# A change to a kernel

A Trainium2 kernel in raw Bass. Each change is traced through the code before it is run; then its result is given, and at the end why.

## The inputs

From the reference program:

~~~python
D_MODEL = 2048
BATCH = 1
SEQ = 256
DEPTH = 1
HEAD_DIM = 128
N_MIX_HEADS = D_MODEL // HEAD_DIM
NSA_HEADS = N_MIX_HEADS // 2
NSA_KV_GROUPS = 2
NSA_HPG = NSA_HEADS // NSA_KV_GROUPS
NSA_CMP_STRIDE = 16
NSA_CMP_LEN = 2 * NSA_CMP_STRIDE
NSA_SEL_BLOCK = 64
NSA_TOPN = 16
NSA_WINDOW = 512
NSA_FORCE_BONUS = 1.0e4
MOBA_HEADS = N_MIX_HEADS - NSA_HEADS
MOBA_BLOCK = 256
MOBA_TOPK = 3
Q_BLK = 64
MEM_LEN = 256
XA_HEADS = 4
XA_DIM = 128
PEER_HEADS = 8
PEER_NKEYS = 128
PEER_NEXPERTS = PEER_NKEYS * PEER_NKEYS
PEER_QDIM = 256
PEER_TOPK = 16
PEER_TOK_BLK = 128
DN_ALPHA = (2 * DEPTH) ** 0.25
DN_BETA = (8 * DEPTH) ** -0.25
LN_EPS = 1e-5
NSA_Q_COLS = NSA_HEADS * HEAD_DIM
NSA_KV_COLS = NSA_KV_GROUPS * HEAD_DIM
NSA_GATE_COLS = NSA_HEADS * 3
MOBA_COLS = MOBA_HEADS * HEAD_DIM
IN_SPLITS = [NSA_Q_COLS] + [NSA_KV_COLS] * 6 + [NSA_GATE_COLS] + [MOBA_COLS] * 3
IN_COLS = sum(IN_SPLITS)
kernel_name = 'nsa_moba_peer_deepnorm_hybrid'
def setup_inputs(seed: int = 0) -> dict:
    key = jax.random.key(seed)
    ks = jax.random.split(key, 24)
    nrm = lambda k, shape, s: jax.random.normal(k, shape, jnp.float32) * s
    L = DEPTH
    return {
        'x': nrm(ks[0], (BATCH, SEQ, D_MODEL), 1.0),
        'mem': nrm(ks[1], (BATCH, MEM_LEN, D_MODEL), 1.0),
        'w_in': nrm(ks[2], (L, D_MODEL, IN_COLS), D_MODEL ** -0.5),
        'cmp_pe_k': nrm(ks[3], (L, NSA_CMP_LEN, HEAD_DIM), 0.1),
        'cmp_w1_k': nrm(ks[4], (L, NSA_CMP_LEN, HEAD_DIM, HEAD_DIM), (NSA_CMP_LEN * HEAD_DIM) ** -0.5),
        'cmp_w2_k': nrm(ks[5], (L, HEAD_DIM, HEAD_DIM), HEAD_DIM ** -0.5),
        'cmp_pe_v': nrm(ks[6], (L, NSA_CMP_LEN, HEAD_DIM), 0.1),
        'cmp_w1_v': nrm(ks[7], (L, NSA_CMP_LEN, HEAD_DIM, HEAD_DIM), (NSA_CMP_LEN * HEAD_DIM) ** -0.5),
        'cmp_w2_v': nrm(ks[8], (L, HEAD_DIM, HEAD_DIM), HEAD_DIM ** -0.5),
        'w_out': nrm(ks[9], (L, NSA_Q_COLS + MOBA_COLS, D_MODEL), DN_BETA * (NSA_Q_COLS + MOBA_COLS) ** -0.5),
        'ln1_g': 1.0 + nrm(ks[10], (L, D_MODEL), 0.01),
        'ln1_b': nrm(ks[11], (L, D_MODEL), 0.01),
        'xa_wq': nrm(ks[12], (L, D_MODEL, XA_HEADS * XA_DIM), D_MODEL ** -0.5),
        'xa_wkv': nrm(ks[13], (L, D_MODEL, 2 * XA_HEADS * XA_DIM), D_MODEL ** -0.5),
        'xa_wo': nrm(ks[14], (L, XA_HEADS * XA_DIM, D_MODEL), DN_BETA * (XA_HEADS * XA_DIM) ** -0.5),
        'ln2_g': 1.0 + nrm(ks[15], (L, D_MODEL), 0.01),
        'ln2_b': nrm(ks[16], (L, D_MODEL), 0.01),
        'peer_wq': nrm(ks[17], (L, D_MODEL, PEER_HEADS * PEER_QDIM), D_MODEL ** -0.5),
        'peer_subkeys': nrm(ks[18], (L, PEER_HEADS, 2, PEER_NKEYS, PEER_QDIM // 2), (PEER_QDIM // 2) ** -0.5),
        'peer_u': nrm(ks[19], (L, PEER_NEXPERTS, D_MODEL), D_MODEL ** -0.5),
        'peer_v': nrm(ks[20], (L, PEER_NEXPERTS, D_MODEL), DN_BETA),
        'ln3_g': 1.0 + nrm(ks[21], (L, D_MODEL), 0.01),
        'ln3_b': nrm(ks[22], (L, D_MODEL), 0.01),
    }
def setup_inputs(seed=0):
    import zlib
    import numpy as np
    out = dict(_drawn_inputs(seed))
    spreads = {}
    factors = {'cmp_pe_k': 7.832, 'ln3_g': 5.529, 'ln3_b': 5.651}
    for name, (base, spread) in spreads.items():
        noise = np.random.default_rng([zlib.crc32(name.encode()), seed]).standard_normal(out[name].shape)
        drawn = base * np.exp(spread * noise) if base else spread * noise
        out[name] = __import__('jax').numpy.asarray(drawn.astype(out[name].dtype))
    for name, factor in factors.items():
        out[name] = (out[name] * factor).astype(out[name].dtype)
    return out
~~~

## The kernel

This version passes the check below. Parts that the changes do not touch are left out, as marked.

~~~python
from contextlib import ExitStack
import concourse.bass as bass
from concourse import mybir
F32 = mybir.dt.float32
F32R = mybir.dt.float32r
U32 = mybir.dt.uint32
ALU = mybir.AluOpType
ACT = mybir.ActivationFunctionType
AX_X = mybir.AxisListType.X
P = 128
T = 256
TT = T // P
D = 2048
KO = D // P
NQ = D // 512
HD = 128
NSA_H, MOBA_H, GROUPS = 8, 8, 2
CMP_STRIDE, CMP_LEN = 16, 32
N_CMP = T // CMP_STRIDE - 1
XA_H = 4
PEER_H, NKEYS, TOPK = 8, 128, 16
SCALE = float(HD) ** -0.5
ALPHA = 2.0 ** 0.25
EPS = 1e-5
MASKED = -1.0e30
TAKEN = -3.0e38
SLOPES = [2.0 ** (-(i + 1) / 2.0) for i in range(16)]
S_KC = 0
S_W1K = 8
S_NQ = 10
S_W1V = 18
S_GATE = 20
S_V = 21
S_MQK = 33
S_WOUT = 49
S_XK = 65
S_XV = 69
S_XQ = 73
S_XO = 77
S_PQ = 81
EARLY_G = 5
S_U0 = 97
S_V0 = S_U0 + 8 * EARLY_G
S_PEER = S_V0 + 8 * EARLY_G
GROUPS_P = 16
LATE_G = GROUPS_P - EARLY_G
PER_G = 16
N_SLOTS = S_PEER + LATE_G * PER_G
N_EARLY = 8 * EARLY_G
R = 4
AHEAD = R - 1
RP = 8
RV = 4
RH = 3
RL = 5
U_SPLIT = 8
PER_S = U_SPLIT + 8
ND = 192
NS = T - ND
PAIRS = PEER_H * TOPK
GATHERS = PAIRS * NS // P
BUFS = 3
N_NQ, N_GATE, N_MQK, N_XK, N_XQ, N_PQ, N_U = 8, 16, 17, 33, 37, 41, 57
B_KS, B_KW, B_NQ, B_MQ = 0, 2, 4, 12
A_X = 4
A_MIX = A_X + 4
A_MEM = A_MIX + 4
A_H1 = A_MEM + 8
A_XO = A_H1 + XA_H
A_H2 = A_XO + 8
PLAIN = (S_W1K, S_W1K + 1, S_W1V, S_W1V + 1)
UNITS = 24
DEEP = 3
QUAD = 4
STAGE_T = 16
SQ = STAGE_T // QUAD
N_STAGE = ND // STAGE_T
QUADS = ND // QUAD
WHILE_LOADING = 4
CHOICE_S = 8 * EARLY_G - QUADS // 4 - WHILE_LOADING
GELU_G = 7
GELU_I = 7
H2_AT = 31
V_FIRST = 5
IN_EXP, IN_CHOICE = 3, 4
IN_G, IN_LOADING, IN_V0, IN_LATE = 15, 2, 20, 9
IN_LATE_U = 3
class Steps:
    def __init__(self, eng, sem):
        self.eng, self.sem, self.n = eng, sem, 0
    def done(self, ins):
        ins.then_inc(self.sem, 1)
        self.n += 1
    def settle(self):
        self.eng.wait_ge(self.sem, self.n)
def build(nc, a):
    with ExitStack() as ctx:
        def sb(name, shape, dt=F32, c=ctx):
            return c.enter_context(nc.sbuf_tensor(name, shape, dt))
        def sem(name):
            return ctx.enter_context(nc.semaphore(name))
        bank = [ctx.enter_context(nc.psum_tensor(f"bank{i}", [P, 512], F32)) for i in range(8)]
# ... lines 103 to 123 left out
        with ExitStack() as c0:
            CW = T + 16
            cmpT = sb("cmpT", [P, 4, CW], F32, c0)
# ... lines 127 to 158 left out
            gb = sb("gb", [P, 2, D], c=c1)
            mem_raw = sb("mem_raw", [P, KO, T], c=c1)
            xk = sb("xk", [P, XA_H, T], c=c1)
# ... lines 162 to 210 left out
        SQUARES = [P, PEER_H, TOPK, TOPK]
        def early_chunk(k):
            flat = early[:].rearrange("p c t -> p (c t)")
            return flat[:, k * ND:(k + 1) * ND]
        def raw_slot(n):
            if n < N_EARLY:
                return experts[:, n % RP, :], x_part[n % RP], n // RP + 1
            if n < 2 * N_EARLY:
                m = n - N_EARLY
                return experts[:, m % RV, :], x_part[m % RV], N_EARLY // RP + m // RV + 1
            k = n - 2 * N_EARLY
            if k % RL < RV:
                return experts[:, k % RL, :], x_part[k % RL], N_EARLY // RP + N_EARLY // RV + k // RL + 1
            return late_raw[:], late_part, k // RL + 1
        def split_slot(m):
            if m < N_EARLY:
                return N_EARLY + m
            g, i = (m - N_EARLY) // PER_S, (m - N_EARLY) % PER_S
            return 2 * N_EARLY + PER_G * g + (i if i < U_SPLIT else i + 8 - U_SPLIT)
        def split_u(g, i):
            return N_EARLY + PER_S * (g - EARLY_G) + i
        def split_v(g, i):
            return N_EARLY + PER_S * (g - EARLY_G) + U_SPLIT + i
        def plain_u(g, i):
            return N_EARLY + (8 - U_SPLIT) * (g - EARLY_G) + i - U_SPLIT
        def split(m):
            slot = split_b[:] if m % RH == 0 else split_a[:, m % RH - 1]
            return slot[:, 0, :], slot[:, 1, :]
# ... lines 239 to 344 left out
        gdram = nc.dram_tensor("gate_matrix", (P, N_STAGE, P, STAGE_T), F32, kind="Internal").ap()
# ... lines 346 to 390 left out
        def _(pool):
# ... lines 392 to 422 left out
            for k in range(2):
                if k:
                    pool.wait_ge(ln_ready, 8)
                for j, name in enumerate((f"ln{k + 1}_g", f"ln{k + 1}_b")):
                    pool.dma_start(gb[:, j, :], a[name].partition_broadcast(P)).then_inc(gb_landed, 16)
            pool.wait_ge(ln_ready, 16)
            pool.wait_ge(slots_done, S_PQ + 1)
# ... lines 430 to 455 left out
        def _(pe):
            PASSES = ((0, 0), (0, 1), (1, 0))
# ... lines 458 to 480 left out
            def row_slot(s, q, nq, outs, fresh=None):
# ... lines 482 to 485 left out
                for t in range(TT):
                    for j in range(4):
                        k = 4 * q + j
                        for n, (x, w) in enumerate(PASSES):
                            last = pe.matmul(outs[t][:, :], act[x][:, k, t * P:(t + 1) * P],
                                             ring[w][:, r, j * 512:(j + 1) * 512],
                                             start=(q == 0 and j == 0 and n == 0),
                                             stop=(q == nq - 1 and j == 3 and n == 2))
                last.then_inc(slots_done, 1)
            def pair(m):
                return bank[2 + 2 * (m % 2)], bank[3 + 2 * (m % 2)]
# ... lines 497 to 502 left out
            def compress(kv, l):
                half, j = l // 16, l % 16
                s = (S_W1K, S_W1V)[kv] + half
                if l == 0:
                    pe.wait_ge(blocks_ready, kv + 1)
                if j == 0:
                    pe.wait_ge(landed[s % R], 16 * (s // R + 1))
                last = pe.matmul(bank[6 + kv][:, 0:32], ring_raw[:, s % R, j * P:(j + 1) * P], blocks[:, l, :],
                                 start=(l == 0), stop=(l == CMP_LEN - 1))
                if j == 15:
                    last.then_inc(slots_done, 1)
# ... lines 514 to 553 left out
            def scores(u):
                qb, kb, _, _ = units[u]
                out = bank[4 + u % 2]
                pe.matmul(out[:, 0:P], qkT[:, qb, 0:P], qkT[:, kb, 0:P], start=True, stop=True)
                pe.matmul(out[:, P:384], qkT[:, qb, P:T], qkT[:, kb, :], start=True, stop=True).then_inc(s_ready, 1)
            def turn(u):
                pe.wait_ge(p_ready, 2 * (u + 1))
                if u >= 2:
                    pe.wait_ge(pt_out, u - 1)
                for i in range(3):
                    last = pe.transpose(bank[6 + u % 2][:, i * P:(i + 1) * P], z[:, u % DEEP, i * P:(i + 1) * P], ident[:])
                last.then_inc(pt_done, 1)
            def weigh(u):
                _, _, h, vcol = units[u]
                i, kind = u // 3, u % 3
                out = bank[3 if kind == 2 else 2]
                if i and kind == 0:
                    pe.wait_ge(head_out, 2 * i - 1)
                if i and kind == 2:
                    pe.wait_ge(head_out, 2 * i)
                if kind == 0:
# ... lines 575 to 581 left out
            def moba_blocks(upto):
                nonlocal done
                while done < min(upto, 2 * MOBA_H):
                    pe.wait_ge(tb_out, N_MQK + done - 1)
                    block_slot(S_MQK + done, N_MQK + done)
                    done += 1
# ... lines 588 to 607 left out
            for j in range(NQ):
                if j >= 2:
                    pe.wait_ge(dve_nb, 2 * (j - 1))
                for q in range(4):
                    row_slot(S_WOUT + 4 * j + q, q, 4, pair(3 + j), fresh=A_X + HEAD_QUARTERS.index(q) + 1 if j == 0 else None)
            for b in range(XA_H):
                pe.wait_ge(tb_out, N_XK + b - 1)
                block_slot(S_XK + b, N_XK + b, fresh=[A_MIX + 1 + q for q in range(4)] if b == 0 else None)
            pe.wait_ge(dve_nb, 6)
            def turn_residual(kq, banks, ready):
                pe.wait_ge(ln_ready, ready)
                for t in range(TT):
                    for i in range(4):
                        k = 4 * kq + i
                        last = pe.transpose(bank[banks[t]][:, i * P:(i + 1) * P], hres[:, t, k * P:(k + 1) * P], ident[:])
                    last.then_inc(ht_done, 1)
# ... lines 624 to 630 left out
            def turn_weights(h):
                pe.wait_ge(xp_ready, 2 * (h + 1))
                if h >= 2:
                    pe.wait_ge(xt_out, h - 1)
                for kb in range(2):
                    for t in range(TT):
                        c = kb * T + t * P
                        last = pe.transpose(bank[6 + h % 2][:, c:c + P], xp[:, h, t * T + kb * P:t * T + kb * P + P], ident[:])
                last.then_inc(xt_done, 1)
            def cross_scores(h):
                pe.wait_ge(tb_out, N_XQ + h + 1)
                for t in range(TT):
                    last = pe.matmul(bank[2 + h][:, t * T:(t + 1) * T], xq[:, h, t * P:(t + 1) * P], xk[:, h, :],
                                     start=True, stop=True)
                last.then_inc(xs_ready, 1)
            for b in range(XA_H):
                pe.wait_ge(tb_out, N_XQ + b - 1)
                block_slot(S_XQ + b, N_XQ + b, fresh=[A_MEM + 2 * (q + 1) for q in range(4)] if b == 0 else None)
# ... lines 649 to 652 left out
            turn_weights(0)
            cross_scores(XA_H - 1)
            for h in range(XA_H):
                if h + 1 < XA_H:
                    turn_weights(h + 1)
                pe.wait_ge(xt_out, h + 1)
# ... lines 659 to 665 left out
            for t in range(TT):
                for j in range(NQ):
# ... lines 668 to 670 left out
                    for i in range(4):
                        for n, (x, w) in enumerate(PASSES):
                            last = pe.matmul(bank[XO_BANKS[t][j]][:, :], act[x][:, i, t * P:(t + 1) * P],
                                             ring[w][:, r, i * 512:(i + 1) * 512], start=(i == 0 and n == 0),
                                             stop=(i == 3 and n == 2))
                    last.then_inc(slots_done if t else xo_first, 1)
            for t in range(TT):
# ... lines 678 to 696 left out
            def early_slot(k, tiles=(0, KO)):
                if tiles[0] == 0:
                    pe.wait_ge(tb_out, N_U + k - 1)
                    pe.wait_ge(x_part[k % RP], 16 * (k // RP + 1))
                for ko in range(*tiles):
                    last = pe.matmul(bank[(N_U + k) % 2][:, 0:ND], experts[:, k % RP, ko * P:(ko + 1) * P], h2T[:, ko, :],
                                     start=(ko == 0), stop=(ko == KO - 1))
                if tiles[1] == KO:
                    last.then_inc(u_done, 1)
# ... lines 706 to 725 left out
            def split_products(c, hi, lo, whole, j, first, final, fresh=False):
                rest = bank[C_BANK + j]
                pe.matmul(whole[:, :], w_split[:, c, 0:P], hi, start=first, stop=False, skip_group_check=True)
                pe.matmul(whole[:, :], w_split[:, c, ND:ND + P], hi, start=False, stop=False, skip_group_check=True)
                pe.matmul(rest[:, :], w_split[:, c, ND + P:ND + 2 * P], hi, start=fresh, stop=False, skip_group_check=True)
                pe.matmul(whole[:, :], w_split[:, c, 0:P], lo, start=False, stop=final, skip_group_check=True)
                return pe.matmul(rest[0:ND - P, :], w_split[:, c, P:ND], lo, start=False, stop=final, skip_group_check=True)
            def rest_products(c, hi, lo, j):
                rest = bank[C_BANK + j]
                pe.matmul(rest[:, :], w_split[:, c, ND + P:ND + 2 * P], hi, start=False, stop=False, skip_group_check=True)
                return pe.matmul(rest[0:ND - P, :], w_split[:, c, P:ND], lo, start=False, stop=(c == 7), skip_group_check=True)
            def whole_products(c, hi, lo, whole, first, final):
                pe.matmul(whole[:, :], w_split[:, c, 0:P], hi, start=first, stop=False, skip_group_check=True)
                pe.matmul(whole[:, :], w_split[:, c, ND:ND + P], hi, start=False, stop=False, skip_group_check=True)
                return pe.matmul(whole[:, :], w_split[:, c, 0:P], lo, start=False, stop=final, skip_group_check=True)
            pe.wait_ge(idx_out, 2)
            for c in range(N_EARLY):
# ... lines 743 to 746 left out
                for j in V0_LAST if final else V0_FIRST:
                    if c == 0 and j == 0:
                        pe.wait_ge(g_out, QUADS)
                    if c == 0 and j == 2:
                        pe.wait_ge(tb_out, N_U + N_EARLY)
                    cols = slice(j * 512, (j + 1) * 512)
                    last = split_products(c % 8, hi[:, cols], lo[:, cols], bank[V0_BANKS[j]], j, c == 0, final, c == 0)
                    if final and j != V0_LAST[-1]:
                        last.then_inc(v_bank, 1)
                last.then_inc(split_used, 1)
            def folded(j):
                pe.wait_ge(c_out, j + 1)
                if j >= 2:
                    pe.wait_ge(dve_nb, 16 + j - 1)
                cols = slice(j * 512, (j + 1) * 512)
                pe.matmul(bank[j % 2][:, :], fold[:, NS:NS + P], hrow[:, cols], start=True, stop=False)
                pe.matmul(bank[j % 2][:, :], fold[:, 0:P], accC[:, cols], start=False, stop=True).then_inc(back_ready, 1)
            def bank_free(g, i):
                if i < U_SPLIT:
                    pe.wait_ge(sum_out, U_SPLIT * (g - EARLY_G) + i + 1)
                else:
                    pe.wait_ge(tb_out, N_U + plain_u(g, i) + 1)
            for g in range(EARLY_G, GROUPS_P):
# ... lines 770 to 797 left out
                for j in range(NQ):
                    pe.wait_ge(v_out, 4 + max(0, NQ * (g - EARLY_G) + j - 1))
                    if g == GROUPS_P - 1 and j == NQ - 1:
                        break
                    for half in range(2):
# ... lines 803 to 811 left out
                        last.then_inc(split_used, 1)
                    if g == GROUPS_P - 1 and 0 < j < NQ - 1:
                        if j == 1:
                            pe.wait_ge(row_used, 2 * GATHERS)
# ... lines 816 to 831 left out
        def _(act):
            st = Steps(act, act_step)
            def high(s, lap=None):
                r, laps = s % R, 16 * (s // R + 1)
                act.wait_ge(landed[r], laps if lap is None else lap * (16 // R) + laps)
                if s == S_PQ:
                    act.copy(pq_first[:, 0], ring_raw[:, r, :]).then_inc(hi_ready, 1)
                    return
                if lap is not None:
                    act.wait_ge(slots_done, lap + (s - AHEAD))
                elif s >= R:
                    act.wait_ge(slots_done, s - AHEAD)
                n = 1 if s in PLAIN else 2048
                act.copy(ring_hi[:, r, 0:n], ring_raw[:, r, 0:n]).then_inc(hi_ready, 1)
            def deviation(n, t=slice(0, TT)):
                act.wait_ge(var_ready, n)
                act.activation(rstd[:, t], rstd[:, t], ACT.Sqrt).then_inc(rstd_ready, 1)
            def rows_out(s, m, dst):
                act.wait_ge(slots_done, s + 1)
                for t in range(TT):
                    act.copy(dst(t), bank[2 + 2 * (m % 2) + t][:, :]).then_inc(act_nb, 1)
            def block_cross(s, n, scale=None):
                act.wait_ge(slots_done, s + 1)
                if n >= 2:
                    act.wait_ge(tb_out, n - 1)
                if scale is None:
                    ins = act.copy(bcross[:, n % 2, :], bank[n % 2][:, T:2 * T])
                else:
                    ins = act.mul(bcross[:, n % 2, :], bank[n % 2][:, T:2 * T], scale)
                ins.then_inc(block_half, 1)
# ... lines 862 to 876 left out
            def hidden(kv):
                act.wait_ge(slots_done, (S_W1K, S_W1V)[kv] + 2)
                act.activation(hidT[:, kv, :], bank[6 + kv][:, 0:32], ACT.Gelu_apprx_tanh).then_inc(hid_ready, 1)
# ... lines 880 to 892 left out
            for s in range(S_V, S_MQK):
# ... lines 894 to 902 left out
                if (s - S_V) % 4 == 3:
                    m = (s - S_V) // 4
                    rows_out(s, m, lambda t: vN[:, t, 512 * m:512 * (m + 1)])
            for b in range(2):
                act.wait_ge(vc_psum, b + 1)
# ... lines 908 to 911 left out
            def exponentials(u):
                act.wait_ge(nm_ready, u + 1)
                for t, (c0, c1) in enumerate(((0, P), (P, 384))):
                    act.activation(z[:, u % DEEP, c0:c1], z[:, u % DEEP, c0:c1], ACT.Exp, bias=nm[:, u % DEEP, t:t + 1],
                                   accum_out=rs[:, u % DEEP, t:t + 1]).then_inc(e_done, 1)
            def turned_out(u):
                act.wait_ge(pt_done, u + 1)
                if u >= 2:
                    act.wait_ge(pv_done, u - 1)
                act.copy(pT[:, u % 2, :], bank[6 + u % 2][:, 0:384]).then_inc(pt_out, 1)
            def out_of_bank(u):
                h, i, kind = units[u][2], u // 3, u % 3
                if kind:
                    act.wait_ge(pv_done, u + 1)
                    act.copy(heads[:, h, :], bank[3 if kind == 2 else 2][:, 0:T]).then_inc(head_out, 1)
            done = 0
            def moba_blocks(upto):
                nonlocal done
                while done < min(upto, 2 * MOBA_H):
                    high(S_MQK + done + AHEAD)
                    block_cross(S_MQK + done, N_MQK + done, SCALE if done % 2 == 0 else None)
                    done += 1
# ... lines 934 to 950 left out
            for k in HEAD_QUARTERS[2:]:
                q = slice(4 * k, 4 * k + 4)
                act.wait_ge(head_out, 16)
                act.copy(actT_hi[:, q, :], heads[:, q, :]).then_inc(act_hi, 1)
            for s in range(S_WOUT, S_XK):
                high(s + AHEAD)
                if s >= S_XK - 4:
                    k = s - (S_XK - 4)
                    q = slice(4 * k, 4 * k + 4)
                    act.wait_ge(mem_landed, 16)
                    act.wait_ge(slots_done, s + 1)
                    act.copy(actT_hi[:, q, :], mem_raw[:, q, :]).then_inc(act_hi, 1)
            high(S_XK + AHEAD)
            deviation(1)
            for b in range(XA_H):
                if b:
                    high(S_XK + b + AHEAD)
                block_cross(S_XK + b, N_XK + b)
            def residual_high(kq, first):
                for t in range(TT):
                    act.wait_ge(ht_done, first + 2 * kq + t + 1)
                    act.copy(actT_hi[:, 4 * kq:4 * kq + 4, t * P:(t + 1) * P],
                             bank[HT_BANKS[kq % 2][t]][:].rearrange("p (k t) -> p k t", k=4)).then_inc(act_hi, 1)
            for q in range(4):
                high(S_XV + q + AHEAD)
                act.wait_ge(slots_done, S_XV + q + 1)
                residual_high(q, 0)
            rows_out(S_XV + 3, 7, lambda t: xv[:, t, :])
            def cross_exp(h):
                act.wait_ge(xm_ready, h + 1)
                for t in range(TT):
                    act.activation(xp[:, h, t * T:(t + 1) * T], bank[2 + h][:, t * T:(t + 1) * T], ACT.Exp,
                                   bias=xm[:, h, t:t + 1], scale=SCALE, accum_out=xr[:, h, t:t + 1]).then_inc(xe_done, 1)
            for b in range(XA_H):
                high(S_XQ + b + AHEAD)
                block_cross(S_XQ + b, N_XQ + b)
                if b >= 2:
                    cross_exp(b - 2)
            def weights_out(h):
                act.wait_ge(xt_done, h + 1)
                if h >= 2:
                    act.wait_ge(xo_done, h - 1)
                act.copy(xpT[:, h % 2, :], bank[6 + h % 2][:, :]).then_inc(xt_out, 1)
            cross_exp(2)
            weights_out(0)
            cross_exp(3)
            for h in range(1, XA_H + 1):
                if h < XA_H:
                    weights_out(h)
                if h:
# ... lines 1001 to 1007 left out
            def turned_high(t, q):
                n = (P, ND - P)[t]
                act.wait_ge(ht_done, 8 + 4 * t + q + 1)
                turned = bank[XO_BANKS[t][q]][:].rearrange("p (k t) -> p k t", k=4)
                act.copy(actT_hi[:, 4 * q:4 * q + 4, t * P:(t + 1) * P], turned).then_inc(act_hi, 1)
                act.copy(h2T[:, 4 * q:4 * q + 4, t * P:t * P + n], turned[:, :, 0:n]).then_inc(h2_ready, 1)
# ... lines 1014 to 1021 left out
            for b in range(16):
                if b and b + AHEAD < 16:
                    high(S_PQ + b + AHEAD)
                block_cross(S_PQ + b, N_PQ + b)
# ... lines 1026 to 1028 left out
            def early_activation(k):
                act.wait_ge(u_done, k + 1)
                act.activation(early_chunk(k), bank[(N_U + k) % 2][:, 0:ND], ACT.Gelu_apprx_tanh).then_inc(tb_out, 1)
# ... lines 1032 to 1042 left out
            for n in range(QUADS):
                sn, q4 = n // SQ, n % SQ
                b = sn % 2
                if q4 == 0 and sn >= 2:
                    act.wait_ge(stage_out[b], 16 * (sn // 2))
                act.wait_ge(g_mm, n + 1)
# ... lines 1049 to 1055 left out
            def load_gates(q):
                if q >= 2:
                    act.wait_ge(wt_ready, 8 * (q - 1))
                act.dma_start(gbuf[:, q % 2], gdram[:, :, 8 * q:8 * q + 8, :]).then_inc(g_landed[q % 2], 16)
            def split_high(m):
                tile, landing, count = raw_slot(split_slot(m))
                act.wait_ge(landing, 16 * count)
                if m >= RH:
                    act.wait_ge(split_used, m - RH + 1)
                elif m:
                    act.wait_ge(u_done, N_EARLY - 4 + 2 * m)
                act.copy(split(m)[0], tile).then_inc(split_hi, 1)
            def w_high(c):
                act.wait_ge(wt_ready, c + 1)
                if c >= 8:
                    act.wait_ge(split_used, c - 7 if c < N_EARLY else split_u(c // 8, 0))
                act.copy(w_split[:, c % 8, 2 * ND:2 * ND + NS], wt[:, c % 2, P:ND])
                act.copy(w_split[:, c % 8, 0:ND], wt[:, c % 2, :]).then_inc(w_hi, 1)
                if c % 8 == 7 and c // 8 + 2 < GROUPS_P:
                    load_gates(c // 8 + 2)
            early_activation(N_EARLY - WHILE_LOADING)
# ... lines 1077 to 1097 left out
            for g in range(EARLY_G, GROUPS_P):
# ... lines 1099 to 1109 left out
                for i in range(8):
                    if i + RH < 8 or g < GROUPS_P - 1:
                        split_high(split_v(g, i + RH))
                    if g == GELU_G and i == GELU_I:
                        act.wait_ge(row_used, GATHERS)
                        act.activation(wpair[:], apair[:], ACT.Gelu_apprx_tanh).then_inc(wpair_gelu, 1)
                    if g == GROUPS_P - 1 and i % 2:
                        if i < 7:
                            act.wait_ge(split_used, split_v(g, i) + 1)
                        else:
                            act.wait_ge(rest_done, 1)
                        act.copy(accC[:, i // 2 * 512:(i // 2 + 1) * 512], bank[C_BANK + i // 2][:, :]).then_inc(c_out, 1)
            deviation(4, slice(1, 2))
            deviation(5, slice(0, 1))
        @block.vector
        def _(dve):
            st = Steps(dve, dve_step)
            def low(s, lap=None):
                r = s % R
                dve.wait_ge(hi_ready, s + 1 if lap is None else lap + (s + 1))
                if s == S_PQ:
                    part((pq_first[:, 0], pq_first[:, 1]), ring_raw[:, r, :]).then_inc(lo_ready, 1)
                    return
                n = 1 if s in PLAIN else 2048
                dve.tensor_tensor(ring_lo[:, r, 0:n], ring_raw[:, r, 0:n], ring_hi[:, r, 0:n].bitcast(F32),
                                  ALU.subtract).then_inc(lo_ready, 1)
            def block_sum(n, dst, scale=1.0):
                dve.wait_ge(block_half, n + 1)
                dve.scalar_tensor_tensor(out=dst, in0=bank[n % 2][:, 0:T], scalar=scale, in1=bcross[:, n % 2, :], op0=ALU.mult,
                                         op1=ALU.add).then_inc(tb_out, 1)
            def part(ap, src):
                return dve.tensor_tensor(ap[1], src, ap[0].bitcast(F32), ALU.subtract)
            for k in range(4):
                q = slice(4 * k, 4 * k + 4)
                dve.wait_ge(act_hi, k + 1)
                part((actT_hi[:, q, :], actT_lo[:, q, :]), act_raw[:, q, :]).then_inc(act_lo, 1)
                c = slice(512 * k, 512 * k + 512)
                for r in range(2):
                    if k < 3:
                        dve.wait_ge(first_hi, 2 * k + r + 1)
                    else:
                        dve.wait_ge(hi_ready, r + 1)
                    part((ring_hi[:, r, c], ring_lo[:, r, c]), ring_raw[:, r, c]).then_inc(first_lo if k < 3 else lo_ready, 1)
            for s in range(2, AHEAD):
                low(s)
            dve.wait_ge(act_lo, A_X)
            st.done(dve.memset(cmpT[:, :, T:], 0.0))
            for s in range(4):
                low(s + AHEAD)
                block_sum(s, cmpT[:, s, 0:T])
            def blocks_sum(kv):
                dve.wait_ge(const_landed, 32)
                for g in range(GROUPS):
                    src = cmpT[:, 2 * kv + g, 0:CW]
                    windows = bass.AP(src.tensor, src.offset, [src.ap[0], [1, CMP_LEN], [CMP_STRIDE, 16]])
                    ins = dve.tensor_tensor(blocks[:, :, 16 * g:16 * g + 16], windows,
                                            pe_raw[:, kv, :].unsqueeze(2).broadcast_to([P, CMP_LEN, 16]), ALU.add)
                    st.done(ins)
                st.settle()
                dve.sem_inc(blocks_ready, 1)
            dve.wait_ge(tb_out, 4)
            st.settle()
            blocks_sum(0)
            for s in range(4, S_W1K):
                low(s + AHEAD)
                block_sum(s, qkT[:, s - 4, :])
            for s in range(S_W1K, S_NQ):
                low(s + AHEAD)
            dve.wait_ge(slots_done, S_W1K + 2)
            blocks_sum(1)
            for s in range(S_NQ, S_GATE):
                low(s + AHEAD)
                if s < S_W1V:
                    block_sum(N_NQ + s - S_NQ, qkT[:, B_NQ + s - S_NQ, :], SCALE)
            dve.wait_ge(hid_ready, 2)
            st.done(dve.memset(hid_m[:], 0.0))
            st.settle()
            for h in range(NSA_H):
                g = h // (NSA_H // GROUPS)
                ins = dve.tensor_copy(hid_m[:, h, 16 * h:16 * h + N_CMP], hidT[:, 1, 16 * g:16 * g + N_CMP])
            ins.then_inc(hidm_ready, 1)
            for s in range(S_GATE, S_V + 5):
                low(s + AHEAD)
                if s == S_GATE:
                    block_sum(N_GATE, gateT[:])
            dve.wait_ge(gate_exp, 1)
            gflat = gates[:].rearrange("p t h b -> p (t h b)")
            st.done(dve.tensor_scalar(gflat, gflat, 1.0, None, ALU.add))
            st.settle()
            st.done(dve.reciprocal(gflat, gflat))
            dve.wait_ge(sc_psum, 1)
            dve.wait_ge(consts, NSA_H)
            st.done(dve.tensor_tensor(zc[:].rearrange("p t h n -> p (t h n)"), bank[6][:, 0:256],
                                      distc[:].rearrange("p t h n -> p (t h n)"), ALU.add))
            st.settle()
            th = lambda ap: ap[:].rearrange("p t h -> p (t h)")
            thn = lambda ap: ap[:].rearrange("p t h n -> p (t h) n")
            wide = lambda ap: th(ap).unsqueeze(2).broadcast_to([P, TT * NSA_H, 16])
            st.done(dve.tensor_reduce(th(mc), thn(zc), AX_X, ALU.max))
            st.settle()
            dve.tensor_tensor(thn(zc), thn(zc), wide(mc), ALU.subtract).then_inc(zc_ready, 1)
            low(S_V + 5 + AHEAD)
            dve.wait_ge(ec_ready, 1)
            st.done(dve.tensor_tensor(thn(pc), thn(pc), thn(maskc), ALU.mult))
# ... lines 1214 to 1225 left out
            for s in range(S_V + 6, S_MQK):
                low(s + AHEAD)
            units = causal_units()
            def biased(u):
                h = units[u][2]
                slope = SLOPES[2 * h] if h < NSA_H else SLOPES[2 * (h - NSA_H) + 1]
                dve.wait_ge(s_ready, u + 1)
                if u >= DEEP:
                    dve.wait_ge(pt_done, u - DEEP + 1)
                dve.scalar_tensor_tensor(out=z[:, u % DEEP, :], in0=dist[:], scalar=slope, in1=bank[4 + u % 2][:, 0:384],
                                         op0=ALU.mult, op1=ALU.add).then_inc(z_done, 1)
                dve.wait_ge(z_done, u + 1)
                for t, (c0, c1) in enumerate(((0, P), (P, 384))):
                    ins = dve.tensor_reduce(nm[:, u % DEEP, t:t + 1], z[:, u % DEEP, c0:c1], AX_X, ALU.max, negate=True)
                ins.then_inc(nm_ready, 1)
            def normed(u):
                h = units[u][2]
                dve.wait_ge(e_done, 2 * (u + 1))
                if u >= DEEP:
                    dve.wait_ge(p_ready, 2 * (u - DEEP + 1))
                ins = dve.reciprocal(rr[:, u % DEEP, :], rs[:, u % DEEP, :])
                if h < NSA_H:
                    st.done(ins)
                    st.settle()
                    ins = dve.tensor_tensor(rr[:, u % DEEP, :], rr[:, u % DEEP, :], gates[:, :, h, 1 + u % 3], ALU.mult)
                ins.then_inc(r_ready, 1)
            done = 0
            def moba_blocks(upto):
                nonlocal done
                while done < min(upto, 2 * MOBA_H):
                    low(S_MQK + done + AHEAD)
                    block_sum(N_MQK + done, qkT[:, B_MQ + done, :], SCALE if done % 2 == 0 else 1.0)
                    done += 1
            moba_blocks(2)
            biased(0)
            biased(1)
            normed(0)
            for u in range(UNITS):
                if u + 2 < UNITS:
                    biased(u + 2)
                if u + 1 < UNITS:
                    normed(u + 1)
                moba_blocks(3 + (2 * u + 2) // 3)
            def add_rows(s, bank0, j, scale, nb, stat):
                for t in range(TT):
                    h = hres[:, t, j * 512:(j + 1) * 512]
                    dve.scalar_tensor_tensor(out=h, in0=h, scalar=scale, in1=bank[bank0 + t][:, :], op0=ALU.mult,
                                             op1=ALU.add).then_inc(dve_nb, 1)
                if stat:
                    dve.wait_ge(dve_nb, nb)
                    for t in range(TT):
                        st.done(dve.bn_stats(stats[:, t, j, :], hres[:, t, j * 512:(j + 1) * 512]))
            def norm(gains, n, meanwhile=()):
                spare = list(meanwhile)
                st.settle()
                for t in range(TT):
                    st.done(dve.bn_aggr(mv2[:, t, :], stats[:, t].rearrange("p j c -> p (j c)")))
                st.settle()
                st.done(dve.tensor_scalar(rstd[:], mv2[:, :, 1], EPS, None, ALU.add))
                st.settle()
                dve.reciprocal(rstd[:], rstd[:]).then_inc(var_ready, 1)
                if spare:
                    spare.pop(0)()
                dve.wait_ge(gb_landed, 32 * n)
                turn = n if n == 1 else n + 1
                for j in range(NQ + 1):
                    if j == 1:
                        dve.wait_ge(rstd_ready, turn)
                    marked = st.n
                    if j < NQ:
                        c = slice(j * 512, (j + 1) * 512)
                        for t in range(TT):
                            st.done(dve.scalar_tensor_tensor(out=hres[:, t, c], in0=hres[:, t, c], scalar=mv2[:, t, 0:1],
                                                             in1=gains[:, 0, c], op0=ALU.subtract, op1=ALU.mult))
                    if j:
                        c = slice((j - 1) * 512, j * 512)
                        dve.wait_ge(dve_step, marked)
                        for t in range(TT):
                            dve.scalar_tensor_tensor(out=hres[:, t, c], in0=hres[:, t, c], scalar=rstd[:, t:t + 1],
                                                     in1=gains[:, 1, c], op0=ALU.mult, op1=ALU.add).then_inc(ln_ready, 1)
                    if spare and j == 2:
                        spare.pop(0)()
            def add_folded(j):
                h = hres[:, 1, j * 512:(j + 1) * 512]
                dve.wait_ge(back_ready, j + 1)
                dve.scalar_tensor_tensor(out=h, in0=h, scalar=ALPHA, in1=bank[j % 2][:, :], op0=ALU.mult,
                                         op1=ALU.add).then_inc(dve_nb, 1)
                dve.wait_ge(dve_nb, 16 + j + 1)
                st.done(dve.bn_stats(stats[:, 1, j, :], h))
            def residual_low(kq, hi_first):
                for t in range(TT):
                    dve.wait_ge(act_hi, hi_first + 2 * kq + t + 1)
                    sl = (slice(None), slice(4 * kq, 4 * kq + 4), slice(t * P, (t + 1) * P))
                    part((actT_hi[sl], actT_lo[sl]),
                         bank[HT_BANKS[kq % 2][t]][:].rearrange("p (k t) -> p k t", k=4)).then_inc(act_lo, 1)
            for n, k in enumerate(HEAD_QUARTERS):
                q = slice(4 * k, 4 * k + 4)
                dve.wait_ge(act_hi, A_X + n + 1)
                part((actT_hi[:, q, :], actT_lo[:, q, :]), heads[:, q, :]).then_inc(act_lo, 1)
            for j in range(NQ):
                for q in range(4):
                    s = S_WOUT + 4 * j + q
                    low(s + AHEAD)
                    if j == NQ - 1:
                        k = slice(4 * q, 4 * q + 4)
                        dve.wait_ge(act_hi, A_MIX + q + 1)
                        part((actT_hi[:, k, :], actT_lo[:, k, :]), mem_raw[:, k, :]).then_inc(act_lo, 1)
                dve.wait_ge(slots_done, s + 1)
                dve.wait_ge(res_landed, 16)
                add_rows(s, 2 + 2 * ((3 + j) % 2), j, ALPHA, 2 * (j + 1), True)
            def first_blocks():
                low(S_XK + 1 + AHEAD)
                block_sum(N_XK, xk[:, 0, :])
            norm(gb, 1, [lambda: low(S_XK + AHEAD), first_blocks])
            for b in range(2, XA_H):
                low(S_XK + b + AHEAD)
                block_sum(N_XK + b - 1, xk[:, b - 1, :])
            for q in range(4):
                low(S_XV + q + AHEAD)
                if q == 0:
                    block_sum(N_XK + XA_H - 1, xk[:, XA_H - 1, :])
                residual_low(q, A_MEM)
            def cross_max(h):
                dve.wait_ge(xs_ready, h + 1)
                st.done(dve.tensor_reduce(xm[:, h, :], bank[2 + h][:].rearrange("p (t k) -> p t k", t=TT), AX_X, ALU.max))
                st.settle()
                dve.tensor_scalar(xm[:, h, :], xm[:, h, :], -SCALE, None, ALU.mult).then_inc(xm_ready, 1)
            for b in range(XA_H):
                low(S_XQ + b + AHEAD)
                block_sum(N_XQ + b, xq[:, b, :])
                if b >= 2:
                    cross_max(b - 2)
            def cross_norm(h):
                dve.wait_ge(xe_done, 2 * (h + 1))
                st.done(dve.reciprocal(xr[:, h, :], xr[:, h, :]))
                st.settle()
                for t in range(TT):
                    dve.tensor_scalar(xp[:, h, t * T:(t + 1) * T], xp[:, h, t * T:(t + 1) * T], xr[:, h, t:t + 1], None,
                                      ALU.mult).then_inc(xp_ready, 1)
            cross_norm(0)
            cross_max(2)
            cross_norm(1)
            cross_max(3)
            for h in range(2, XA_H):
                cross_norm(h)
            for h in range(XA_H):
                dve.wait_ge(act_hi, A_H1 + h + 1)
                part((actT_hi[:, h, :], actT_lo[:, h, :]), bank[h % 2][:, 0:T]).then_inc(act_lo, 1)
            def add_half(t, j):
                dve.wait_ge(slots_done if t else xo_first, S_XO + j + 1 if t else j + 1)
                h = hres[:, t, j * 512:(j + 1) * 512]
                dve.scalar_tensor_tensor(out=h, in0=h, scalar=ALPHA, in1=bank[XO_BANKS[t][j]][:, :], op0=ALU.mult,
                                         op1=ALU.add).then_inc(dve_nb, 1)
                dve.wait_ge(dve_nb, 8 + 4 * t + j + 1)
                st.done(dve.bn_stats(stats[:, t, j, :], h))
            def half_variance(t):
                st.settle()
                st.done(dve.bn_aggr(mv2[:, t, :], stats[:, t].rearrange("p j c -> p (j c)")))
                st.settle()
                st.done(dve.tensor_scalar(rstd[:, t:t + 1], mv2[:, t, 1:2], EPS, None, ALU.add))
                st.settle()
                dve.reciprocal(rstd[:, t:t + 1], rstd[:, t:t + 1]).then_inc(var_ready, 1)
            def centred(t, j, gains):
                h = hres[:, t, j * 512:(j + 1) * 512]
                st.done(dve.scalar_tensor_tensor(out=h, in0=h, scalar=mv2[:, t, 0:1], in1=gains[:, 0, j * 512:(j + 1) * 512],
                                                 op0=ALU.subtract, op1=ALU.mult))
                return st.n
            def scaled(t, j, gains, mark, turn):
                h = hres[:, t, j * 512:(j + 1) * 512]
                dve.wait_ge(dve_step, mark)
                dve.wait_ge(rstd_ready, turn)
                dve.scalar_tensor_tensor(out=h, in0=h, scalar=rstd[:, t:t + 1], in1=gains[:, 1, j * 512:(j + 1) * 512],
                                         op0=ALU.mult, op1=ALU.add).then_inc(ln_ready, 1)
            def half_low(t, q):
                dve.wait_ge(act_hi, A_XO + 4 * t + q + 1)
                dve.wait_ge(h2_ready, 4 * t + q + 1)
                sl = (slice(None), slice(4 * q, 4 * q + 4), slice(t * P, (t + 1) * P))
                part((actT_hi[sl], actT_lo[sl]),
                     bank[XO_BANKS[t][q]][:].rearrange("p (k t) -> p k t", k=4)).then_inc(act_lo, 1)
            low(S_XO + 3)
            add_half(0, 0)
            low(S_PQ)
            for j in range(1, NQ):
                add_half(0, j)
            half_variance(0)
            add_half(1, 0)
            dve.wait_ge(gb_landed, 64)
            marks = [centred(0, j, gb) for j in range(2)]
            for j in range(NQ):
                scaled(0, j, gb, marks[j], 2)
                if j + 2 < NQ:
                    marks.append(centred(0, j + 2, gb))
            for j in range(1, NQ):
                add_half(1, j)
            half_variance(1)
            half_low(0, 0)
            half_low(0, 1)
            marks = [centred(1, j, gb) for j in range(2)]
            scaled(1, 0, gb, marks[0], 3)
            half_low(0, 2)
            scaled(1, 1, gb, marks[1], 3)
            marks.append(centred(1, 2, gb))
            half_low(1, 0)
            scaled(1, 2, gb, marks[2], 3)
            marks.append(centred(1, 3, gb))
            half_low(1, 1)
            scaled(1, 3, gb, marks[3], 3)
            half_low(0, 3)
            half_low(1, 2)
            half_low(1, 3)
            for b in range(1, R):
                low(S_PQ + b)
            for b in range(16):
                block_sum(N_PQ + b, pq[:, b, :])
                if b + R < 16:
                    low(S_PQ + b + R)
            def best16(n, values, top, index):
                for b in range(n):
# ... lines 1444 to 1478 left out
            def gathers(upto):
                nonlocal seen
                while seen < min(upto, 2 * GATHERS):
                    gathered(seen)
                    seen += 1
            for t in (1, 0):
                dve.wait_ge(key_psum, 2)
                dve.wait_ge(key_out, 4)
                best16(16, lambda b: bank[4 + b // 4][:, (b % 4) * P:(b % 4 + 1) * P] if t else sc[:, b, :],
                       lambda b, i: sv[:, b, 8 * i:8 * i + 8], lambda b, i: si[:, b, 8 * i:8 * i + 8])
                st.done(dve.tensor_copy(sif[:], si[:]))
                halves = sv[:].rearrange("p (h c) k -> p h c k", c=2)
                st.done(dve.tensor_tensor(cand, halves[:, :, 0, :].unsqueeze(3).broadcast_to(SQUARES),
                                          halves[:, :, 1, :].unsqueeze(2).broadcast_to(SQUARES), ALU.add))
                st.settle()
                pairs = lambda h: cand[:, h].rearrange("p i j -> p (i j)")
                best16(PEER_H, pairs,
                       lambda h, i: tv[:, t, h, 8 * i:8 * i + 8], lambda h, i: tj[:, h, 8 * i:8 * i + 8])
                st.done(dve.tensor_copy(gsum[:, t], tv[:, t, :, 0]))
                st.done(dve.tensor_scalar(tji[:, 0], tj[:], 4, None, ALU.logical_shift_right))
                st.done(dve.tensor_scalar(tji[:, 1], tj[:], TOPK - 1, None, ALU.bitwise_and))
                st.settle()
                st.done(dve.tensor_copy(tjf[:], tji[:]))
                spread = lambda ap: ap.unsqueeze(2).broadcast_to([P, PEER_H, TOPK])
                dve.tensor_tensor(tv[:, t], tv[:, t], spread(gsum[:, t]), ALU.subtract).then_inc(tv_ready, 1)
                st.settle()
# ... lines 1505 to 1515 left out
                if t == 1:
                    flat = lambda c: pick[:, 1, c].rearrange("p h k -> p (h k)")
                    st.done(dve.scalar_tensor_tensor(out=eixf[:], in0=flat(0), scalar=float(NKEYS), in1=flat(1), op0=ALU.mult,
                                                     op1=ALU.add))
# ... lines 1520 to 1547 left out
            def split_low(m):
                hi, lo = split(m)
                dve.wait_ge(split_hi, m + 1)
                dve.tensor_tensor(lo, raw_slot(split_slot(m))[0], hi.bitcast(F32), ALU.subtract).then_inc(split_lo, 1)
            def gated(src, c):
                if c % 8 == 0:
                    dve.wait_ge(g_landed[c // 8 % 2], 16 * (c // 16 + 1))
                if c >= 2:
                    dve.wait_ge(w_ready, c - 1)
                staged = lambda ap: ap.rearrange("p (s t) -> p s t", s=N_STAGE)
                dve.tensor_tensor(staged(wt[:, c % 2, :]), staged(src), gbuf[:, c // 8 % 2, :, c % 8, :],
                                  ALU.mult).then_inc(wt_ready, 1)
            def w_low(c):
                dve.wait_ge(w_hi, c + 1)
                w, whole = w_split[:, c % 8, :], wt[:, c % 2, :]
                dve.tensor_tensor(w[:, ND:2 * ND], whole, w[:, 0:ND].bitcast(F32), ALU.subtract).then_inc(w_ready, 1)
            def gather_experts(g, j):
                cols = slice(j * 512, (j + 1) * 512)
                dve.wait_ge(split_used, split_v(g, 2 * j + 1) + 1)
                dve.wait_ge(v_out, 4 + max(0, NQ * (g - EARLY_G - 1) + j + 1))
                dve.tensor_tensor(hres[:, 0, cols], hres[:, 0, cols], bank[2 + j % 2][:, :], ALU.add).then_inc(v_out, 1)
            def last_norm(t, turn):
                dve.wait_ge(gb_landed, 96)
                marks = [centred(t, j, gb3) for j in range(2)]
                for j in range(NQ):
                    scaled(t, j, gb3, marks[j], turn)
                    if j + 2 < NQ:
                        marks.append(centred(t, j + 2, gb3))
# ... lines 1576 to 1610 left out
            for g in range(EARLY_G, GROUPS_P):
# ... lines 1612 to 1629 left out
                for i in range(8):
                    if last_group and i == 7:
                        add_folded(NQ - 1)
                        half_variance(1)
                        last_norm(1, 4)
                    if i % 2:
                        j = i // 2
                        gather_experts(g, j)
                        if last_group:
                            dve.wait_ge(v_out, 4 + NQ * (LATE_G - 1) + j + 1)
                            st.done(dve.bn_stats(stats[:, 0, j, :], hres[:, 0, j * 512:(j + 1) * 512]))
                            if 0 < j < NQ - 1:
                                add_folded(j - 1)
                    if last_group and i == 6:
                        add_folded(NQ - 2)
                    if i + RH < 8 or not last_group:
# ... lines 1646 to 1649 left out
HT_BANKS = ((6, 7), (2, 3))
HEAD_QUARTERS = (0, 2, 1, 3)
XO_BANKS = ((2, 3, 4, 5), (1, 0, 6, 7))
HALF_LOW = (4, 5, 7, 8)
# ... lines 1654 to 1656 left out
C_BANK = 4
def causal_units():
    units = []
    for h in range(NSA_H):
        g = h // (NSA_H // GROUPS)
        units.append((B_NQ + h, B_KS + g, h, g * HD))
        units.append((B_NQ + h, B_KW + g, h, 256 + g * HD))
        units.append((B_MQ + 2 * h, B_MQ + 2 * h + 1, NSA_H + h, 512 + h * HD))
    return units
def lay_out(x):
    import numpy as np
    f = {k: np.asarray(v) for k, v in x.items()}
    def columns(w):
        n = w.shape[1] // P
        return w.reshape(KO, P, n, P).transpose(2, 1, 0, 3).reshape(n, P, KO * P)
    def rows(w):
        q, n = w.shape[0] // 512, w.shape[1] // 512
        return w.reshape(q, 4, P, n, 512).transpose(3, 0, 2, 1, 4).reshape(n * q, P, 2048)
# ... lines 1675 to 1684 left out
    for s, n in ((S_W1K, "cmp_w1_k"), (S_W1V, "cmp_w1_v")):
        stream[s:s + 2] = f[n][0].reshape(2, 16, P, P).transpose(0, 2, 1, 3).reshape(2, P, 2048)
    stream[S_WOUT:S_XK] = rows(f["w_out"][0])
    stream[S_XK:S_XV] = columns(f["xa_wkv"][0][:, 0:512])
    stream[S_XV:S_XQ] = rows(f["xa_wkv"][0][:, 512:1024])
    stream[S_XQ:S_XO] = columns(f["xa_wq"][0])
# ... lines 1691 to 1699 left out
    pe = np.ascontiguousarray(np.stack([f["cmp_pe_k"][0].T, f["cmp_pe_v"][0].T], axis=1))
    turned = lambda z: np.ascontiguousarray(z[0].T.reshape(KO, P, T).transpose(1, 0, 2))
    return {
        "stream": stream,
# ... lines 1704 to 1710 left out
        "peer_v": f["peer_v"][0],
        **{f"ln{i}_{n}": np.ascontiguousarray(f[f"ln{i}_{n}"][0]) for i in (1, 2, 3) for n in "gb"},
    }
def kernel(**inputs):
    import concourse.bacc as bacc
    from concourse.bass_utils import run_bass_kernel_spmd
    nc = bacc.Bacc("TRN2", target_bir_lowering=False, num_devices=1)
    arrays = lay_out(inputs)
    aps = {n: nc.dram_tensor(f"in_{n}", v.shape, F32, kind="ExternalInput").ap() for n, v in arrays.items()}
    aps["out"] = nc.dram_tensor("out", (T, D), F32, kind="ExternalOutput").ap()
    build(nc, aps)
    r = run_bass_kernel_spmd(nc, [{f"in_{n}": v for n, v in arrays.items()}], core_ids=[0])
    return r.results[0]["out"].reshape(1, T, D)
~~~

## The check

Each version is built for the chip and then run in the instruction-level simulator with its race detector on. The run must end, and the outputs must be finite and agree with the reference within bounds. A version can fail by a data race, a semaphore race, a deadlock, NaN or inf, wrong values, a read of memory that it has not written, or a refusal by the build. The simulator fills memory that was never written with NaN and refuses most reads of bytes that still belong to an earlier tile.

## Change 1, to the kernel above

~~~diff
--- before.py
+++ after.py
@@ -1155,8 +1155,8 @@
             dve.wait_ge(act_lo, A_X)
             st.done(dve.memset(cmpT[:, :, T:], 0.0))
             for s in range(4):
+                block_sum(s, cmpT[:, s, 0:T])
                 low(s + AHEAD)
-                block_sum(s, cmpT[:, s, 0:T])
             def blocks_sum(kv):
                 dve.wait_ge(const_landed, 32)
                 for g in range(GROUPS):
@@ -1333,13 +1333,14 @@
                 dve.wait_ge(slots_done, s + 1)
                 dve.wait_ge(res_landed, 16)
                 add_rows(s, 2 + 2 * ((3 + j) % 2), j, ALPHA, 2 * (j + 1), True)
-            def first_blocks():
+            def second_block():
+                block_sum(N_XK + 1, xk[:, 1, :])
                 low(S_XK + 1 + AHEAD)
-                block_sum(N_XK, xk[:, 0, :])
-            norm(gb, 1, [lambda: low(S_XK + AHEAD), first_blocks])
+            norm(gb, 1, [lambda: low(S_XK + AHEAD), lambda: block_sum(N_XK, xk[:, 0, :]), second_block])
             for b in range(2, XA_H):
                 low(S_XK + b + AHEAD)
-                block_sum(N_XK + b - 1, xk[:, b - 1, :])
+                if b < XA_H - 1:
+                    block_sum(N_XK + b, xk[:, b, :])
             for q in range(4):
                 low(S_XV + q + AHEAD)
                 if q == 0:
~~~

### Trace

1. Diff, hunk by hunk.
 - Loop `for s in range(4)` on VectorE: `block_sum(s, cmpT[:, s, 0:T])` now precedes `low(s + AHEAD)`. It touches `bank[s % 2]`, `bcross`, `tb_out`, `ring_lo` and `lo_ready`.
 - `first_blocks` goes. `norm` gets three callables: `low(S_XK + AHEAD)`, `block_sum(N_XK, xk[:, 0, :])` and `second_block`, which holds `block_sum(N_XK + 1, xk[:, 1, :])` and `low(S_XK + 1 + AHEAD)`.
 - The loop `for b in range(2, XA_H)` now sums block b itself, for b = 2 only. Block 3 stays in the `q == 0` branch.

2. First hunk: can `block_sum(0)` wait on something that only `low(3)` releases? It waits `block_half` >= 1, which ScalarE gives after `slots_done` >= 1. The lows of slots 0, 1 and 2 are issued before the loop (`range(2, AHEAD)` is slot 2). `low(3)` is the low half of slot 3, not of slot 0. The body of `block_slot` is left out, but slot 0 can need no half of slot 3.

3. Middle and last trips. At s = 1, `block_sum(1)` needs slot 1. The printed ScalarE wait for `high(4)` is `slots_done` >= 1, already met. At s = 3, `block_sum(3)` needs slot 3, whose low came at trip 0, and `high(6)` needs `slots_done` >= 3. PE's bank reuse gains nothing to wait for, since `tb_out` rises earlier. The first hunk holds; `slots_done` guards `ring_lo` through `high`.

4. Second hunk: how many callables does `norm` run? `spare = list(meanwhile)` has three entries. One is popped at `if spare: spare.pop(0)()` after `var_ready`. The loop `for j in range(NQ + 1)` pops only under `if spare and j == 2`, an `if` that is true once. So two run and `second_block` is never called. Nothing after the loop empties the list.

5. What is missing, then: `block_sum(34)` (one `tb_out` increment and every write of `xk[:, 1, :]`) and `low(69)` (one `lo_ready` increment and the slot-69 contents of `ring_lo[:, 1]`).

6. Counting `tb_out`. Blocks 0 to 15 give 16, the gate 17, MoBA's sixteen 33. `block_sum(33)` makes 34. At b = 2, `block_sum(35)` waits `block_half` >= 36. ScalarE's `block_cross(67, 35)` needs `tb_out` >= 34 and PE's b = 2 needs `tb_out` >= 34; both are met, so `tb_out` becomes 35. PE's b = 3 needs 35, met. `block_sum(36)` makes 36, where the previous code had 37.

7. Does the missing `lo_ready` stop anything here? The wait inside `row_slot` is left out. If it asks for s + 1, slot 69 needs 70, and `low(70)` supplies that count while `ring_lo[:, 1]` still holds slot 65's low half. That would be a stale operand. Later slots get their count one low late, and `high(s + 1)` needs `slots_done` >= s - 2 besides its wait on `landed[r]`, so no cycle is visible from this.

8. XQ phase. PE's b-th block waits `tb_out` >= 36 + b: b = 0 wants 36, met; b = 3 wants 39. The sums of blocks 37 to 40 raise it to 37, 38, 39 and 40. ScalarE's `block_cross(n)` wants n - 1, met each time. After the XQ loop the value is 40.

9. `cross_scores(h)` waits `tb_out` >= N_XQ + h + 1 = 38 + h. For h = 0, 1, 2 these are 38, 39, 40, all reachable. `cross_scores(XA_H - 1)` waits for 41. VectorE's next `tb_out` increments are `block_sum(N_PQ + b)`, far later; ScalarE's are in `early_activation`, later still. VectorE first reaches `cross_max(3)`, waiting `xs_ready` >= 4, and the fourth `xs_ready` increment comes only from `cross_scores(3)`. PE waits for VectorE and VectorE for PE, on every schedule.

10. On the way, `cross_scores(1)` reads `xk[:, 1, :]`, which nothing in this version wrote under that name. Its bytes are either NaN fill or leftovers of an earlier buffer in that scope; the printed lines do not settle which. Its NaN could be reported before the stall only if the simulator stops on an intermediate value.

11. Races: PE's overwrite of bank 0 by block 36 follows `tb_out` 35, behind `block_half` 36. That comes after ScalarE's read of block 34's cross half, and VectorE no longer reads block 34. No unordered pair appears there.

12. Weighing: the unpopped callable leaves `tb_out` at 40 where 41 is awaited, a certain cycle between PE and VectorE. The unwritten `xk` read and the stale `ring_lo` come earlier but do not stop the run by themselves. The forecast is a deadlock, with NaN or an unwritten read as the alternative.

Verdict before the run: it deadlocks (chance of passing: 2 in 100).

### Result

The version read memory that it had not written, or went out of bounds.

~~~text
RuntimeError: Attempt to read data for sbuf tensor xk (id: 52) accessed memory that's potentially conflicting with
  - vN (line 99, 
~~~

## Trying a fix

Steps 4 and 10: `second_block` is never popped, so `xk` (id: 52) is read in `xk[:, 1, :]` while `vN` (line 99; the message is cut there) still holds those bytes. The repair must call it within `norm`; popping from `j == 2` onward keeps the change's order.

~~~diff
--- before.py
+++ after.py
@@ -1304,5 +1304,5 @@
                             dve.scalar_tensor_tensor(out=hres[:, t, c], in0=hres[:, t, c], scalar=rstd[:, t:t + 1],
                                                      in1=gains[:, 1, c], op0=ALU.mult, op1=ALU.add).then_inc(ln_ready, 1)
-                    if spare and j == 2:
+                    if spare and j >= 2:
                         spare.pop(0)()
             def add_folded(j):
~~~

`second_block` now runs at j = 3, so `xk[:, 1, :]` is written, `low(69)` is issued and `tb_out` reaches 41 for `cross_scores(3)`. The new risk is block 34 being summed before `low(69)`: block 34 uses slot 66, whose low is earlier, and `high(69)` needs only `slots_done` 66, so no cycle appears. The left-out waits in `block_slot` remain a small risk. Chance of passing: 92 in 100.

The patched version passed the check.

The passed run confirms that all three callables now run. The patch cures the fault, gives up nothing of the change, and was not run on a chip. "The repair must call it within `norm`" is too strong: a call right after `norm` would also supply the write. "`high(69)` needs only `slots_done` 66" leaves out its wait on `landed[r]`. The first hunk was never tested alone.

## Why change 1 failed

The check's own rule decides: most reads of bytes that still belong to an earlier tile are refused, and this one was. Before the change, `norm`'s two pops matched two callables, and the b = 2 trip wrote `xk[:, 1, :]`.

A chip would be harmed too, by the code: scores from leftover bytes, then a hang, since `tb_out` stops at 40 and `cross_scores(3)` waits for 41. Not run.

The trace in hindsight. The counts in steps 6, 8 and 9 hold on recount. Step 12 ranked wrongly: "The unwritten `xk` read and the stale `ring_lo` come earlier but do not stop the run by themselves."

Step 10 had considered only NaN surfacing, "only if the simulator stops on an intermediate value". The check says outright that most reads of bytes of an earlier tile are refused, so leftovers can stop the run at the read, as they did here. The order was in hand: `cross_scores(1)` passes its wait at 39, while the cycle needs 41, so the read is met first. The deadlock follows from the counts, but this simulator stops before it.

Step 7's stale operand would likely be a second fault: slot 69 shares `ring_lo[:, 1]` with slot 65, and `low(69)` is skipped. Whether it gives wrong values was not run; the patched version does not have it, because `second_block` runs.

To carry over. When callables are passed to a helper that pops them at fixed points, count the pops against the list. If a write is lost, compare the semaphore value that admits its first reader with the value at which a later wait stalls, and remember that this simulator refuses most reads themselves where the bytes still belong to an earlier tile.
